# A change to a kernel

A Trainium2 kernel in raw Bass. Each change is traced through the code before it is run; then its result is given, and at the end why.

## The inputs

From the reference program:

~~~python
D_MODEL = 1024
BATCH = 1
SEQ = 256
DEPTH = 1
HEAD_DIM = 64
HEADS_PER_GROUP = 8
ATTN_GROUPS = ((128, 1), (512, 4), (2048, 16))
N_GROUPS = len(ATTN_GROUPS)
N_ATTN_HEADS = N_GROUPS * HEADS_PER_GROUP
ATTN_WIDTH = HEADS_PER_GROUP * HEAD_DIM
QKV_WIDTH = N_GROUPS * 3 * ATTN_WIDTH
BLOCK = 128
POOL_WINDOWS = (2, 4, 8, 16)
POOL_GROUPS = len(POOL_WINDOWS)
POOL_WIDTH = D_MODEL // 2
PGW = POOL_WIDTH // POOL_GROUPS
NUM_BUCKETS = 32
MAX_DISTANCE = 2048
EPS = 1e-6
SPLIT_SIZES = (QKV_WIDTH, ATTN_WIDTH, POOL_WIDTH, POOL_WIDTH, D_MODEL, D_MODEL)
SPLIT_POINTS = (QKV_WIDTH,
                QKV_WIDTH + ATTN_WIDTH,
                QKV_WIDTH + ATTN_WIDTH + POOL_WIDTH,
                QKV_WIDTH + ATTN_WIDTH + 2 * POOL_WIDTH,
                QKV_WIDTH + ATTN_WIDTH + 2 * POOL_WIDTH + D_MODEL)
IN_WIDTH = QKV_WIDTH + ATTN_WIDTH + 2 * POOL_WIDTH + 2 * D_MODEL
DEPTH_2 = 2
GRID_W = 64
CTX_LEN = 256
MIX_HALF = D_MODEL // 2
RET_HEADS = 4
def setup_inputs(seed=0):
    out = dict(first_inputs(seed))
    for name, value in second_inputs(seed + 1).items():
        if name != "x":
            out[name + "_2"] = value
    return out
def setup_inputs(seed=0):
    import zlib
    import numpy as np
    out = dict(_drawn_inputs(seed))
    spreads = {}
    factors = {'norm_g': 3.026,
     'b_ada': 8.0,
     'ev_gla_gk_b_2': 8.0,
     'ev_gla_norm_g_2': 28.425,
     'od_sink_2': 35.451}
    for name, (base, spread) in spreads.items():
        noise = np.random.default_rng([zlib.crc32(name.encode()), seed]).standard_normal(out[name].shape)
        drawn = base * np.exp(spread * noise) if base else spread * noise
        out[name] = __import__('jax').numpy.asarray(drawn.astype(out[name].dtype))
    for name, factor in factors.items():
        out[name] = (out[name] * factor).astype(out[name].dtype)
    return out
~~~

## The kernel

This version passes the check below. Parts that the changes do not touch are left out, as marked.

~~~python
import math
from contextlib import ExitStack
import numpy as np
import concourse.bass as bass
from concourse import mybir
P = 128
D = 1024
KT = D // P
S = 256
NT = S // P
HEADS, HD, GROUPS = 8, 64, 3
DILS = (1, 4, 16)
# ... lines 13 to 24 left out
RAW, SPL, LEAD, GSP, GSA, GSB = 2, 4, 3, 8, 3, 2
# ... lines 26 to 91 left out
def build(nc, a, out, cst, at, keep, scratch):
# ... lines 93 to 95 left out
    with ctx:
# ... lines 97 to 101 left out
        def sb(name, shape, dt=f32, where=ctx):
            return where.enter_context(nc.sbuf_tensor(name, shape, dt))
# ... lines 104 to 129 left out
        with ExitStack() as e:
            graw_a = [sb(f"graw_a{i}", [P, 2, 512], where=e) for i in range(GSA)]
        strip_b = sb("strip_b", [P, 2, GROUPS, 256], f32r, A)
        sb("beside_strip", [P, GSA * 1024 - 2 * GROUPS * 256], where=A)
# ... lines 134 to 156 left out
            poolM = sb("poolM", [P, 4, NT, S], where=e)
        with ExitStack() as e:
            gaT, gpT = [sb(n, [P, KT, S], where=e) for n in ("gaT", "gpT")]
        mg_hi, mg_lo = [sb(n, [P, KT, S], f32r, A) for n in ("mg_hi", "mg_lo")]
        with ExitStack() as e:
            sb("beside_line", [P, 1536], where=e)
            pre = [sb(f"pre{i}", [P, 2, 512], where=e) for i in range(GSP)]
        with ExitStack() as e:
            qT = sb("qT", [P, GROUPS, 4, S], where=e)
            kT = sb("kT", [P, GROUPS, 4, S], where=e)
            vR = sb("vR", [P, GROUPS, NT, 512], where=e)
            prob.append(sb("prob1", [P, 768], where=e))
            anti_r = sb("anti_r", [P, P], f32r, e)
        with ExitStack() as e:
            with ExitStack() as e2:
                at_hi, at_lo = [sb(n, [P, 4, S], f32r, e2) for n in ("at_hi", "at_lo")]
            crow = sb("crow", [P, 2, D], where=e)
            grow_a = sb("grow_a", [P, D], where=e)
            frow = sb("frow", [P, D], where=e)
            tmpa = sb("tmpa", [P, NT, D], where=e)
        mg_sum = flat(tmpa)
        A.close()
        T = 2 * S
        B = ExitStack()
        graw_both = sb("graw_b", [P, GSB, 2, 512], where=B)
        graw_b = [graw_both[:, i] for i in range(GSB)]
        lrow = graw_both.rearrange("p i a b -> p i (a b)")
        sb("shift_a", [P, 16], where=B)
        a_hi, a_lo = [sb(n, [P, KT, T], f32r, B) for n in ("a_hi", "a_lo")]
        sb("shift_tr", [P, 16], where=B)
        trB = [sb(f"trB{i}", [P, T], where=B) for i in range(2)]
        with ExitStack() as e:
            gy = sb("gy", [P, 4, D], where=e)
            vv = sb("vv", [P, 4, 512], where=e)
            qd = sb("qd", [P, 4, T], where=e)
            with ExitStack() as e2:
                grow_ev = sb("grow_ev", [P, 2, D], where=e2)
            ki = sb("ki", [P, 4, T], where=e)
            kir = sb("kir", [P, 4, P], where=e)
            with ExitStack() as e2:
                la = sb("la", [P, 4, 512], where=e2)
            kv = sb("kv", [P, 8, DV], where=e)
            sp = [sb(f"sp{i}", [P, 8, DV], where=e) for i in range(2)]
            dec = sb("dec", [P, 4, 8], where=e)
            lgam = sb("lgam", [P, 12], where=e)
            ssq = sb("ssq", [P, 3, 4, 8], where=e)
            ex = [sb(f"ex{i}", [P, T], where=e) for i in range(2)]
            with ExitStack() as e2:
                lrT = sb("lrT", [2 * RANK + 1, T], where=e2)
                gkw = sb("gkw", [2 * RANK + 1, 2 * RH * DK], where=e2)
            sc = [sb(f"sc{i}", [P, 4, P], where=e) for i in range(2)]
            sc2 = sb("sc2", [P, 4, P], where=e)
        with ExitStack() as e:
            Y = sb("Y", [P, 4, D], where=e)
            bns = sb("bns", [P, 4, 4, 6], where=e)
# ... lines 212 to 218 stand in the diff
                sq_ = sb("sq", [P, T], where=e2)
                gtmp = sb("gtmp", [P, T], where=e2)
            grow = {2: grow_ev[:, 0:1, :], 3: grow_ev[:, 1:2, :], 4: Y[:, 2:4, :], 5: Y[:, 0:2, :], 6: Y[:, 2:4, :]}
            krow = Y[:, 0:2, :].rearrange("p i (m h c n) -> p (i m) h c n", m=2, h=KVH, c=2)
            qrow = Y[:, 2:4, :]
            v_hi, v_lo = [sb(n, [P, 4, UC], f32r, e) for n in ("v_hi", "v_lo")]
            q_both = sb("q_both", [P, QH, S], f32r, e)
            k_hi, k_lo = [sb(n, [P, KVH, T], f32r, e) for n in ("k_hi", "k_lo")]
            eye_r = sb("eye_r", [P, P], f32r, e)
            edge_r = sb("edge_r", [P, NT * P], f32r, e)
            wst = sb("wst", [P, 2, 7, 2], where=e)
            prob1 = [sb(f"wprob{i}", [P, T], where=e) for i in range(3)]
            pT_hi, pT_lo = [flat(a_lo)[:, i * 2048:(i + 1) * 2048].rearrange("p (b g q) -> p b g q", b=4, g=4) for i in range(2)]
            o_hi, o_lo = [flat(a_hi)[:, i * 2048:(i + 1) * 2048].rearrange("p (k n) -> p k n", k=KT) for i in range(2)]
            sink, nsink = stat[:, 44:60], stat[:, 24:40]
            prob1.append(Y[:, 2, 0:T])
            diag = [Y[:, 3, 2 * P * i:2 * P * (i + 1)].rearrange("p (e q) -> p e q", e=2) for i in range(2)]
        X_BANK = [bank[b] for b in (4, 4, 5, 5, 2, 2, 3, 3)]
        LINE_BANK = [bank[b] for b in (6, 4, 5)]
        R = [cres[:, i, :] for i in range(2)] + [xres[:, i, :] for i in range(2)]
        trh = [trB[i // 2][:, (i % 2) * S:(i % 2 + 1) * S] for i in range(4)]
        half_m = [flat(t)[:, 0:KT * S].rearrange("p (k n) -> p k n", k=KT) for t in (m_hi, m_lo)]
        B.close()
        def bf(w, n):
            return w[:, 0:n].bitcast(f32)
        def block(w, k0, kt, c0, cols):
            return w[k0:k0 + kt * P, c0:c0 + cols].rearrange("(k p) n -> p k n", p=P)
        units = []
        def add(w, c0, cols, banks, kt=KT, k0=0):
            units.append((block(w, k0, kt, c0, cols), kt, cols, banks))
        w_in = a["w_in"][0]
        ATT = GROUPS * 3 * 512
        for c0 in (ATT + 512, ATT + 768, ATT + 1024, ATT + 1280):
            add(w_in, c0, UC, 1)
        for c0 in range(0, ATT + 512, UC):
            add(w_in, c0, UC, 1)
        for c0 in range(ATT + 1536, W_IN, UC):
            add(w_in, c0, UC, 1)
        for w in ("w_pool_br", "w_attn_br"):
            for c0 in (0, 512):
# ... lines 259 to 265 stand in the diff
        for c0 in (1536, 1792, 2048, 2304, 2560, 2816, 1024, 0, 256, 512, 1280, 768):
            add(ev, c0, UC, 2)
        U_EVO = len(units)
        for c0 in range(0, D, UC):
            add(a["ev_w_out_2"][0], c0, UC, 2)
        U_M0 = len(units)
        for r in range(4):
            for j in range(4):
                add(a["mlp_w1_2"][0], 1024 * r + UC * j, UC, 2)
            for j in range(4):
                add(a["mlp_w2_2"][0], UC * j, UC, 2, k0=1024 * r)
        U_QKV = len(units)
        qkv = a["od_w_qkv_2"][0]
        add(qkv, D, UC, 2)
        add(qkv, D + UC, UC, 2)
        for c0 in range(0, D, UC):
            add(qkv, c0, UC, 1)
        U_OD = len(units)
        for c0 in range(0, D, UC):
            add(a["od_w_out_2"][0], c0, UC, 1)
        U_M1 = len(units)
        for r in range(4):
            for j in range(4):
                add(a["mlp_w1_2"][1], 1024 * r + UC * j, UC, 1)
            for j in range(4):
                add(a["mlp_w2_2"][1], UC * j, UC, 1, k0=1024 * r)
        before = [0]
        for un in units:
            before.append(before[-1] + un[3])
        freed = [before[u + 1] for u in range(len(units))]
        place = {}
        def in_halves(u0, n):
            for j in range(n):
                for s in range(2):
                    place[u0 + j, s] = before[u0] + n * s + j
                freed[u0 + j] = before[u0] + n + j + 1
        U_LAST = U_M0 + 28
        place[36, 0] = before[36]
        in_halves(U_EV, 4)
        in_halves(U_EVO, 4)
        in_halves(U_M0, 3)
        in_halves(U_LAST, 4)
        in_halves(U_QKV, 2)
        vblocks = [(a["w_ada"][0], 4 * n, n, [(0, 4 * n)]) for n in range(6)]
        M0, M0C, M1, M1C = 24, 72, 120, 168
        PRE_Q = 16
        vblocks += [(a["w_mod_2"][0], 24 + 4 * n, n, [(1, M0 + 4 * n), (2, M0C + 4 * n)]) for n in range(12)]
        vblocks += [(a["w_mod_2"][1], 72 + 4 * n, n,
                     [(1, M1 + 4 * n)] + ([(2, M1C + 4 * n)] if n < 4 else [])) for n in range(12)]
        Q_B = PRE_Q + U_GATES
        def vslot(q):
            return pre[q % GSP] if q < PRE_Q else graw_a[(q - PRE_Q) % GSA] if q < Q_B else graw_b[q % GSB]
        steps = [(h2, qt) for h2 in range(HEADS // 2) for qt in range(NT)]
        A_BANK = ((2, 3), (4, 5))
        def rounds(n, e=0, j=0):
            return 6 * (n // 2) + 2 * (n % 2) + e * (n % 2 + 1) + j
# ... lines 322 to 361 left out
        graw_full = [sem(f"graw_full{i}") for i in range(GSA + GSB)]
# ... lines 363 to 366 left out
        vsum, red_done, mod_done = sem("vsum"), sem("red_done"), sem("mod_done")
        filled = sem("filled")
        tr_full, tr_tmp, tr_hi, tr_lo = sem("tr_full"), sem("tr_tmp"), sem("tr_hi"), sem("tr_lo")
        vchain = sem("vector_chain")
        vec_t, vec_c, cvec_done = sem("vec_t"), sem("vec_c"), sem("cvec_done")
        line_mm, line_done, line_out, strip_full = sem("line_mm"), sem("line_done"), sem("line_out"), [sem("strip_full0"), sem("strip_full1")]
        sq_sum, root, x_scaled = sem("sq_sum"), sem("root"), sem("x_scaled")
        mz_part = sem("mz_part")
        pool_mm, pool_ev, mz_tmp = sem("pool_mm"), sem("pool_ev"), sem("mz_tmp")
# ... lines 376 to 401 left out
        def gfull(q):
            if q < PRE_Q:
                return pre_full[q % GSP], 16 * (q // GSP + 1)
            if q < Q_B:
                return graw_full[(q - PRE_Q) % GSA], 16 * ((q - PRE_Q) // GSA + 1)
            return graw_full[GSA + q % GSB], 16 * ((q - Q_B) // GSB + 1)
        def load_quarter(eng, q):
            w, _b, n, _v = vblocks[q // 4]
            if q < PRE_Q:
                if q >= GSP:
                    eng.wait_ge(gemv_done, q - GSP + 1)
            else:
                ring = GSA if q < Q_B else GSB
                if q >= PRE_Q + ring:
# ... lines 416 to 418 left out
        def _(sp_):
# ... lines 420 to 428 left out
            for q in range(PRE_Q):
# ... lines 430 to 443 left out
                sp_.dma_start(lgam[64 * d:64 * d + 64, 0:4],
                              bass.AP(tensor=th.tensor, offset=th.offset + 4 * d, ap=[[0, 64], [1, 4]])).then_inc(load_th, 16)
            for u in range(39, U_EVO):
                load(u)
            for u in range(U_EVO, U_EVO + LEAD + 1):
                load(u)
            def ln_rows(l, s):
                for i, v in enumerate((a["ln_g_2"], a["ln_b_2"])):
                    sp_.dma_start(lrow[:, i, :], bass.AP(tensor=v.tensor, offset=v.offset + (2 * l + s) * D,
                                                         ap=[[0, P], [1, D]])).then_inc(load_ln, 16)
            sp_.wait_ge(o_mm, 2 * RH)
            sp_.dma_start(cres[:, :, :], a["ctx_2"][0].rearrange("(m p) n -> p m n", p=P)).then_inc(load_cr, 16)
            sp_.wait_ge(gemv_done, U_Q)
            ln_rows(0, 0)
            for u in range(U_EVO + LEAD + 1, U_M0):
                load(u)
            def mlp_loads(l, u0):
                with sp_.Fori(0, 4) as r:
                    for j in range(8):
                        u = u0 + j
                        w = a["mlp_w1_2"][l][:, bass.ds(r * 1024 + UC * j, UC)] if j < 4 else \
                            a["mlp_w2_2"][l][bass.ds(r * 1024, 1024), UC * (j - 4):UC * (j - 3)]
                        sp_.wait_ge(lo_done, at_(u - RAW + 1, r, 8))
                        sp_.dma_start(raw[u % RAW][:, :].rearrange("p (k n) -> p k n", k=KT),
                                      w.rearrange("(k p) n -> p k n", p=P)).then_inc(raw_full[u % RAW], 16)
            mlp_loads(0, U_M0)
            for u in range(U_QKV, U_QKV + LEAD + 1):
                load(u)
            sp_.wait_ge(vsum, 64)
            ln_rows(0, 1)
            sk = a["od_sink_2"]
            sp_.dma_start(sink, bass.AP(tensor=sk.tensor, offset=sk.offset, ap=[[0, P], [1, QH]])).then_inc(load_sk, 16)
            for u in range(U_QKV + LEAD + 1, U_M1):
                load(u)
            sp_.wait_ge(res_mul, RES[2])
            ln_rows(1, 0)
            mlp_loads(1, U_M1)
            sp_.wait_ge(res_mul, RES[3])
            ln_rows(1, 1)
            for m in range(NT):
                sp_.wait_ge(res_mul, RES[3] + 2 * (m + 1))
                sp_.dma_start(out[0, m * P:(m + 1) * P, :], xres[:, m, :]).then_inc(out_done, 16)
            sp_.wait_ge(out_done, 16 * NT)
            sp_.wait_ge(line_out, 16)
        @block_.gpsimd
        def _(pool):
            pool.memset(cwide[:, :, :], 0.0).then_inc(filled, 1)
            pool.memset(cwide2[:, :, :], 0.0).then_inc(filled, 1)
            pool.memset(ones[:, :], 1.0).then_inc(filled, 1)
            pool.memset(relb, 1.0).then_inc(filled, 1)
            pool.memset(stat[:, 40:41], EPS_RMS).then_inc(filled, 1)
            pool.memset(stat[:, 41:42], EPS_LN).then_inc(filled, 1)
            pool.wait_ge(filled, FILLS)
            def load_q(q):
                load_quarter(pool, q)
# ... lines 499 to 514 stand in the diff
                if h2:
                    pool.wait_ge(at_s, 4 * h2 - 1 + e)
                elif e:
                    pool.wait_ge(gemv_done, Q_B)
                pool.dma_start(strip[e][:, :, :, :],
                               bass.AP(tensor=parts.tensor, offset=parts.offset + h * 2 * GROUPS * 384,
                                       ap=[[1, P], [GROUPS * 384, 2], [384, GROUPS], [1, 256]])).then_inc(strip_full[e], 16)
            pool.wait_ge(at_s, 2 * len(steps))
            pool.wait_ge(at_pv, rounds(len(steps)))
            fg = a["final_g"]
            pool.dma_start(frow[:, :], bass.AP(tensor=fg.tensor, offset=fg.offset, ap=[[0, P], [1, D]])).then_inc(load_f, 16)
            pool.memset(gkw[:, :], 0.0).then_inc(filled, 1)
            pool.memset(lrT[:, :], 1.0).then_inc(filled, 1)
            for q in range(Q_B, U_Q):
                load_q(q)
            done = Count()
            def residual(k, tiles):
                pool.wait_ge(load_ln, 32 * (k + 1))
                if k % 2 == 0:
                    pool.tensor_scalar(lrow[:, :, :], lrow[:, :, :], ALPHA, None, ALU.mult).then_inc(res_mul, 1)
                    pool.wait_ge(res_mul, done.up())
                for i in tiles:
                    normalised(pool, LN_CALL[k] + (i // 2 if k < 2 else 0), i)
                    dst = R[i if k < 2 else i + 2]
                    pool.tensor_tensor(dst, Y[:, i, :], lrow[:, 0, :], ALU.mult).then_inc(res_mul, 1)
                    pool.wait_ge(res_mul, done.up())
                    pool.tensor_tensor(dst, dst, lrow[:, 1, :], ALU.add).then_inc(res_mul, 1)
                    done.up()
            residual(0, range(4))
            pool.wait_ge(res_mul, RES[1])
            def loop_loads(r, later):
                for j in range(8):
                    c = r * 1024 + 512 * (4 + j // 4) + (1024 if later else 0)
                    if later or j >= GSB:
                        pool.wait_ge(vsum, at_(2 * (j - 1) + (16 if later else 0), r, 16))
                    w = a["w_mod_2"][1][(j % 4) * 256:(j % 4) * 256 + 256, bass.ds(c, 512)]
                    pool.dma_start(vslot(U_Q + j)[:, :, :], w.rearrange("(k p) n -> p k n", p=P)).then_inc(gfull(U_Q + j)[0], 16)
            loop_loads(0, False)
            with pool.Fori(0, 3) as r:
                loop_loads(r, True)
            residual(1, (2, 3))
            for n in range(PAIRS):
                pool.wait_ge(wa_rc, n + 1)
                if n >= 2:
                    pool.wait_ge(wa_t, 2 * n - 2)
                pool.tensor_tensor(diag[n % 2], spread(ident, [[0, 2], [1, P]]), spread(wst[:, n % 2, 6, :], [[1, 2], [0, P]]),
                                   ALU.mult).then_inc(wa_n, 1)
            residual(2, range(2))
            residual(3, range(2))
            assert done.n == RES[4]
        @block_.tensor
        def _(pe):
            def col_unit(u, hi, lo, T, b, part=(0, 9)):
                _, kt, cols, banks = units[u]
                wh, wl = [w[u % SPL][:, 0:kt * cols].rearrange("p (k n) -> p k n", k=kt) for w in (whi, wlo)]
                pe.wait_ge(lo_done, u + 1)
# ... lines 571 to 626 left out
            def turn_rows(rows):
                for k in range(KT):
# ... lines 629 to 631 left out
                    mm.then_inc(tr_full, 1)
# ... lines 633 to 636 left out
            def second_half(u0, call, hi, lo, blocks):
# ... lines 638 to 641 left out
                pe.wait_ge(mod_done, blocks)
# ... lines 643 to 659 left out
            def gemv(q):
# ... lines 661 to 665 left out
                if r == 0 and n >= 11:
                    pe.wait_ge(mod_done, n)
# ... lines 668 to 676 left out
            def gemv_turn(n):
# ... lines 678 to 681 left out
                if n >= 4:
                    pe.wait_ge(mod_done, n)
# ... lines 684 to 686 left out
                                          const("sel")[:, 2 * v0:2 * v0 + 2 * nv], start=True, stop=True)
                mm.then_inc(red_done, 1)
            gq = [PRE_Q]
            def quarters(n):
                for _ in range(n):
                    gemv(gq[0])
                    gq[0] += 1
            pe.wait_ge(cvec_done, 1)
            for q in range(3):
                gemv(q)
            pe.wait_ge(load_v, 16 * 11)
            nc.tensor.transpose(bank[6][:, 0:NROWS], vrow, ident[0:NROWS, 0:NROWS])
            nc.tensor.transpose(bank[6][:, P:P + NBIAS], brow, ident[0:NBIAS, 0:NBIAS]).then_inc(vec_t, 1)
            for q in range(3, 5):
                gemv(q)
            pe.wait_ge(vec_c, 1)
            gemv_turn(0)
            for q in range(5, 9):
                gemv(q)
            gemv_turn(1)
            pe.wait_ge(x_scaled, 1)
            for k in range(KT):
                for i in range(NT):
                    mm = nc.tensor.transpose(X_BANK[k][:, (k % 2) * S + i * P:(k % 2) * S + (i + 1) * P],
                                             xrow[:, i, k * P:(k + 1) * P], ident)
                mm.then_inc(tr_full, 1)
            pe.wait_ge(load_w, 32)
            pe.wait_ge(filled, FILLS)
            for q in range(9, PRE_Q):
                gemv(q)
                if q == 13:
                    gemv_turn(2)
            gemv_turn(3)
            def distance_line(g):
                nc.tensor.matmul(LINE_BANK[g][0:HEADS, 0:384], relb[:, g * HEADS:(g + 1) * HEADS], hot[:, g, :],
                                 start=True, stop=True).then_inc(line_mm, 1)
            pe.wait_ge(mod_done, 4)
            distance_line(0)
            pe.wait_ge(lo_done, 1)
            wh, wl = [w[0][:, :].rearrange("p (k n) -> p k n", k=KT) for w in (whi, wlo)]
            for k in range(KT):
                pe.wait_ge(tr_lo, k + 1)
                for m in range(NT):
                    ms = slice(m * P, (m + 1) * P)
                    for j, (w, x) in enumerate(((wh, h_hi), (wl, h_hi), (wh, h_lo))):
                        mm = nc.tensor.matmul(bank[0][:, m * UC:(m + 1) * UC], x[:, k, ms], w[:, k, :],
                                              skip_group_check=True, start=(k == 0 and j == 0 and m == 0),
                                              stop=(k == KT - 1 and j == 2))
            mm.then_inc(tile_done, 1)
            for u in range(U_GATES):
                if u == 0:
                    distance_line(1)
                    distance_line(2)
                elif u == 1 or (u >= 4 and (u - 4) % 6 in (4, 5) and u < 22) or u >= 22:
                    row_unit(u, h_hi, h_lo, range(NT), before[u])
# ... lines 742 to 752 stand in the diff
                            mm = nc.tensor.matmul(bank[4 + g // 2][:, (g % 2) * S:(g % 2 + 1) * S],
                                                  u_row[:, s, g * P:(g + 1) * P], poolM[:, g, s, :],
                                                  start=(s == 0), stop=(s == NT - 1))
                        if g % 2:
                            mm.then_inc(pool_mm, 1)
                    for g in range(4):
                        pe.wait_ge(pool_ev, g // 2 + 1)
                        mm = nc.tensor.matmul(bank[6 if g < 2 else 4][:, (g % 2) * S:(g % 2 + 1) * S], pw[:, g, :],
                                              trA[g // 2][:, (g % 2) * S:(g % 2 + 1) * S], start=True, stop=True)
                        if g % 2:
                            mm.then_inc(pool_mm, 1)
            pe.wait_ge(mz_tmp, 2)
            pe.wait_ge(load_k, 16)
            gemv_turn(9)
            pe.wait_ge(mod_done, 10)
            all_taken(pe, before[U_GATES])
            pe.wait_ge(anti_done, 1)
            def logits(n):
                h2, qt = steps[n]
                W = P * (qt + 1)
                for e in range(2):
                    if n:
                        pe.wait_ge(at_p, 2 * n - 1 + e)
                    pe.wait_ge(strip_full[e], 16 * (h2 + 1))
                for g in range(GROUPS):
                    for e in range(2):
                        lane = slice(64 * e, 64 * e + 64)
                        o = bank[A_BANK[e][1]][:, 0:W] if qt and g == 2 else bank[A_BANK[e][0]][:, g * W:(g + 1) * W]
                        nc.tensor.matmul(o, qT[lane, g, h2, qt * P:(qt + 1) * P], kT[lane, g, h2, 0:W],
                                         start=(g == 0 or qt * g == 2), stop=False, skip_group_check=True)
                for e in range(2):
                    for v in range(2):
                        if qt:
                            nc.tensor.matmul(bank[A_BANK[e][0]][:, :], anti_r[:, :],
                                             strip[e][:, v, 0:2, :].rearrange("p g w -> p (g w)"),
                                             start=False, stop=(v == 1), skip_group_check=True)
                            mm = nc.tensor.matmul(bank[A_BANK[e][1]][:, 0:W], anti_r[:, :], strip[e][:, v, 2, :],
                                                  start=False, stop=(v == 1), skip_group_check=True)
                        else:
                            mm = nc.tensor.matmul(bank[A_BANK[e][0]][:, 0:GROUPS * P].rearrange("p (g w) -> p g w", g=GROUPS),
                                                  anti_r[:, :], strip[e][:, v, :, P:256],
                                                  start=False, stop=(v == 1), skip_group_check=True)
                    mm.then_inc(at_s, 1)
            def prob_transposes(n, e, j):
                rc = rounds(n, e, j)
                pe.wait_ge(at_p, 2 * n + e + 1)
                if rc:
                    pe.wait_ge(at_pt, rc)
                for b in range(3):
                    blk = 3 * j + b
                    mm = nc.tensor.transpose(bank[6][:, b * P:(b + 1) * P], prob[e][:, blk * P:(blk + 1) * P], ident)
                mm.then_inc(at_t, 1)
            def values(n, e, j):
                h2, qt = steps[n]
                h, rc = 2 * h2 + e, rounds(n, e, j)
# ... lines 808 to 817 left out
            for n, (h2, qt) in enumerate(steps):
# ... lines 819 to 833 left out
                col_unit(U_GATES + n, h_hi, h_lo, S, before[U_GATES + n])
# ... lines 835 to 1095 left out
            def loop_reduce(j, at):
                pe.wait_ge(vsum, at(8 * (j // 3 + 1), 16))
                pe.wait_ge(mod_done, at(22 + j // 3, 2))
# ... lines 1099 to 1220 left out
        def _(act):
# ... lines 1222 to 1230 left out
                act.wait_ge(tile_done, b + 1)
                return bank[bk(b)]
            for name, rows, src in (("c_2", 8, a["c_2"]), ("c_ctx", 8, a["c_ctx_2"]),
                                    ("norm_g", 8, a["norm_g"]), ("pool_scale", 4, a["pool_scale"]),
                                    ("ln_g", 32, a["ln_g_2"]), ("ln_b", 32, a["ln_b_2"]), ("final_g", 8, a["final_g"]),
                                    ("gla_g", 1, a["ev_gla_norm_g_2"])):
                v = bass.AP(tensor=src.tensor, offset=src.offset, ap=[[P, rows], [1, P]])
                act.dma_start(vrow[ROWS[name]:ROWS[name] + rows, :], v).then_inc(load_v, 16)
            for r0, rows, src in ((0, 24, a["b_ada"][0]), (24, 48, a["b_mod_2"][0]), (72, 48, a["b_mod_2"][1])):
                v = bass.AP(tensor=src.tensor, offset=src.offset, ap=[[P, rows], [1, P]])
                act.dma_start(brow[r0:r0 + rows, :], v).then_inc(load_v, 16)
            act.dma_start(hot[:, :, :], cst[0:BUCKETS + 1, at["hot"][0]:at["hot"][0] + GROUPS * 384]
                          .rearrange("p (g w) -> p g w", g=GROUPS)).then_inc(load_w, 16)
            act.wait_ge(filled, FILLS)
            act.dma_start(relb[0:BUCKETS, :], a["rel_bias"]).then_inc(load_w, 16)
            act.wait_ge(load_x, 16)
            for m in range(NT):
                nc.scalar.activation(flat(za), xres[:, m, :], ACT.Square, accum_out=stat[:, m:m + 1]).then_inc(sq_sum, 1)
                act.wait_ge(sq_sum, m + 1)
            act.wait_ge(vec_c, 3)
            nc.scalar.activation(stat[:, 2:4], stat[:, 0:2], ACT.Sqrt, bias=stat[:, 40:41], scale=1.0 / D).then_inc(root, 1)
            def gemv_take(n):
                act.wait_ge(gemv_done, 4 * n + 4)
                if n >= 2:
                    act.wait_ge(red_done, n - 1)
                nc.scalar.activation(acc[:, (n % 2) * 256:(n % 2 + 1) * 256], bank[1 + 6 * (n % 2) if n < 4 else 7][:, 0:256],
                                     ACT.Copy).then_inc(gemv_row, 1)
            gemv_take(0)
            c0 = ROWS["c_2"]
            nc.scalar.activation(cvec[:, 1:3, :], vecT[:, c0:c0 + 16].rearrange("p (a b) -> p a b", a=2), ACT.Silu)\
                .then_inc(cvec_done, 1)
            nc.scalar.activation(cwide2[:, :, 1:3].rearrange("p k v -> p v k"),
                                 vecT[:, c0:c0 + 16].rearrange("p (a b) -> p a b", a=2), ACT.Silu).then_inc(cvec_done, 1)
            gemv_take(1)
            split_hi(0)
            gemv_take(2)
            gemv_take(3)
            act.wait_ge(tr_full, KT)
            act.wait_ge(aff_done, 1)
            for k in range(KT):
                if k >= 4:
                    act.wait_ge(tr_lo, k - 3)
                nc.scalar.activation(tr4[k % 4], X_BANK[k][:, (k % 2) * S:(k % 2 + 1) * S], ACT.Identity,
                                     bias=mod[:, k:k + 1], scale=aff[:, 0, k:k + 1]).then_inc(tr_tmp, 1)
            split_hi(1)
            split_hi(2)
            for u in range(U_GATES):
                split_hi(u + LEAD)
                if u and u % 4 == 0:
                    gemv_take(3 + u // 4)
                b = before[u]
                src = take(b)[:, :].rearrange("p (m n) -> p m n", m=2)
                if u < 2:
                    dst, f, kw = u_row[:, :, u * UC:(u + 1) * UC], ACT.Copy, {}
                elif u < 4:
# ... lines 1286 to 1291 stand in the diff
                        continue
                    else:
                        dst, f, kw = vR[:, g, :, (j - 4) * UC:(j - 3) * UC], ACT.Copy, {}
# ... lines 1295 to 1301 stand in the diff
                    act.wait_ge(mz_tmp, 2)
                    nc.scalar.activation(flat(mz_hi), flat(u_row), ACT.Copy).then_inc(mz_part, 1)
            gemv_take(9)
            def gate_unit(i):
                b = before[U_GATES + i]
                dst = gaT if i < 4 else gpT
                nc.scalar.activation(dst[:, 2 * (i % 4):2 * (i % 4) + 2, :],
                                     take(b)[:, :].rearrange("p (m n) -> p m n", m=2), ACT.Sigmoid).then_inc(free[bk(b)], 1)
            for n, (h2, qt) in enumerate(steps):
                W = P * (qt + 1)
                for e in range(2):
                    c = 8 + 8 * e
                    act.wait_ge(at_mx, 2 * n + e + 1)
                    if n:
                        act.wait_ge(at_t, rounds(n - 1, e + 1))
                    last = nc.scalar.activation(prob[e][:, 0:(3 - qt) * W], bank[A_BANK[e][0]][:, 0:(3 - qt) * W], ACT.Exp,
                                                bias=stat[:, c + 2:c + 3], accum_out=stat[:, c + 4:c + 5])
                    if qt:
                        last = nc.scalar.activation(prob[e][:, 2 * W:3 * W], bank[A_BANK[e][1]][:, 0:W], ACT.Exp,
                                                    bias=stat[:, c + 2:c + 3], accum_out=stat[:, c + 5:c + 6])
                    last.then_inc(at_p, 1)
                if n:
                    gate_unit(n - 1)
                split_hi(U_GATES + n + LEAD)
            gate_unit(7)
            act.wait_ge(load_k, 16)
            split_hi(35)
            for i in range(2):
                act.wait_ge(za_t, i + 1)
                nc.scalar.activation(flat(at_hi)[:, 512 * i:512 * i + 512], bank[4 + i][:, :], ACT.Copy).then_inc(at_high, 1)
            split_hi(36)
            split_hi(37)
            for i in range(4):
                act.wait_ge(merged, i + 1)
                fs = slice(512 * i, 512 * i + 512)
                nc.scalar.activation(flat(mg_hi)[:, fs], mg_sum[:, fs], ACT.Copy).then_inc(merged_hi, 1)
                if i == 1:
                    split_hi(38)
            act.wait_ge(tile_done, before[36])
            act.dma_start(crow[:, :, :], a["ctx_2"][0].rearrange("(m p) n -> p m n", p=P)).then_inc(load_ctx, 16)
            def affine_rows(t0, c0, scale, shift):
                def high(k):
                    act.wait_ge(tr_tmp, t0 + k + 1)
                    nc.scalar.activation(a_hi[:, k, c0:c0 + S], trh[k % 4], ACT.Copy).then_inc(tr_hi, 1)
                for k in range(KT):
                    act.wait_ge(tr_full, t0 + (k | 1) + 1)
                    if k >= 4:
                        act.wait_ge(tr_lo, t0 + k - 3)
                    nc.scalar.activation(trh[k % 4], bank[4 + k // 2][:, (k % 2) * S:(k % 2 + 1) * S], ACT.Identity,
                                         bias=shift(k), scale=scale(k)).then_inc(tr_tmp, 1)
                    if k:
                        high(k - 1)
                high(KT - 1)
            split_hi(39)
            split_hi(40)
# ... lines 1357 to 1716 left out
        def _(dve):
# ... lines 1718 to 1731 left out
            def take(b):
                dve.wait_ge(tile_done, b + 1)
                return bank[bk(b)]
            def take_mod(n):
                dve.wait_ge(red_done, n + 1)
                b0 = vblocks[n][1]
                b, c0 = (7, 256) if n >= 10 else (6, 0)
                for i, (_cv, col) in enumerate(vblocks[n][3]):
                    last = nc.vector.tensor_tensor(mod[:, col:col + 4], bank[b][:, c0 + 4 * i:c0 + 4 * i + 4], biasT[:, b0:b0 + 4], ALU.add)
                last.then_inc(mod_done, 1)
            dve.wait_ge(filled, FILLS)
            dve.wait_ge(vec_t, 1)
            nc.vector.tensor_copy(cwide[:, :, 0], bank[6][:, 0:8])
            nc.vector.tensor_copy(cvec[:, 0, :], bank[6][:, 0:8]).then_inc(cvec_done, 1)
            dve.wait_ge(vec_t, 2)
            link(nc.vector.tensor_copy(vecT[:, :], bank[6][:, 0:NROWS]))
            nc.vector.tensor_copy(biasT[:, :], bank[6][:, P:P + NBIAS])
            g0 = ROWS["norm_g"]
            nc.vector.tensor_copy(aff[:, 0, :], vecT[:, g0:g0 + KT]).then_inc(vec_c, 1)
            dve.wait_ge(vec_c, 1)
            dve.wait_ge(filled, FILLS)
            nc.vector.tensor_copy(stat[:, 42:43], stat[:, 40:41]).then_inc(vec_c, 2)
            dve.wait_ge(root, 1)
            link(nc.vector.reciprocal(stat[:, 4:6], stat[:, 2:4]))
            for m in range(NT):
                last = nc.vector.tensor_scalar(xrow[:, m, :], xres[:, m, :], stat[:, 4 + m:5 + m], None, ALU.mult)
            last.then_inc(x_scaled, 1)
            split_lo(0)
            dve.wait_ge(red_done, PRE_Q // 4)
            nc.vector.tensor_tensor(mod[:, 0:16], bank[6][:, 256:272], biasT[:, 0:16], ALU.add).then_inc(mod_done, 4)
            dve.wait_ge(mod_done, 4)
            nc.vector.scalar_tensor_tensor(out=aff[:, 0, :], in0=mod[:, 8:16], scalar=1.0, in1=aff[:, 0, :],
                                           op0=ALU.add, op1=ALU.mult).then_inc(aff_done, 1)
            def first_low(k):
                dve.wait_ge(tr_hi, k + 1)
                nc.vector.tensor_tensor(h_lo[:, k, :], tr4[k % 4], h_hi[:, k, :].bitcast(f32), ALU.subtract).then_inc(tr_lo, 1)
            for k in range(KT):
                dve.wait_ge(tr_tmp, k + 1)
                nc.vector.tensor_copy(h_hi[:, k, :], tr4[k % 4]).then_inc(tr_hi, 1)
                if k:
                    first_low(k - 1)
            first_low(KT - 1)
            split_lo(1)
            split_lo(2)
            for g in range(GROUPS):
                dve.wait_ge(line_mm, g + 1)
                link(nc.vector.tensor_copy(line[:, 0, g, :], LINE_BANK[g][0:HEADS, 0:384]))
                nc.vector.tensor_tensor(line[:, 1, g, :], LINE_BANK[g][0:HEADS, 0:384], line[:, 0, g, :].bitcast(f32),
                                        ALU.subtract).then_inc(line_done, 1)
            for u in range(U_GATES):
                split_lo(u + LEAD)
                b = before[u]
                if 4 <= u < 22 and (u - 4) % 6 in (2, 3):
                    g, j = divmod(u - 4, 6)
                    nc.vector.tensor_copy(kT[:, g, 2 * j - 4:2 * j - 2, :], take(b)[:, :].rearrange("p (m n) -> p m n", m=2))\
# ... lines 1787 to 1793 stand in the diff
                        dve.wait_ge(pool_mm, 3 + g // 2)
                        last = nc.vector.scalar_tensor_tensor(
                            out=flat(u_row)[:, g * S:(g + 1) * S], in0=bank[6 if g < 2 else 4][:, (g % 2) * S:(g % 2 + 1) * S],
                            scalar=vecT[:, s0 + g:s0 + g + 1], in1=zpT[:, g, :], op0=ALU.mult, op1=ALU.mult)
                        if g % 2:
                            last.then_inc(mz_tmp, 1)
                    dve.wait_ge(mz_part, 1)
                    nc.vector.tensor_tensor(flat(mz_lo), flat(u_row), flat(mz_hi).bitcast(f32), ALU.subtract).then_inc(mz_part, 1)
            def maximum(n, e):
                qt, c = steps[n][1], 8 + 8 * e
                W = P * (qt + 1)
                dve.wait_ge(at_s, 2 * n + e + 1)
                last = nc.vector.tensor_reduce(stat[:, c:c + 1], bank[A_BANK[e][0]][:, 0:(3 - qt) * W], AX.X, ALU.max)
                if qt:
                    last = nc.vector.tensor_reduce(stat[:, c + 1:c + 2], bank[A_BANK[e][1]][:, 0:W], AX.X, ALU.max)
                link(last)
                nc.vector.tensor_scalar(stat[:, c + 2:c + 3], stat[:, c:c + 1], stat[:, c + qt:c + qt + 1], -1.0, ALU.max, ALU.mult)\
                    .then_inc(at_mx, 1)
            dve.wait_ge(load_k, 16)
            nc.vector.tensor_copy(anti_r[:, :], anti).then_inc(anti_done, 1)
            take_mod(9)
            maximum(0, 0)
            maximum(0, 1)
            for n, (h2, qt) in enumerate(steps):
                for e in range(2):
                    for j in range(qt + 1):
                        rc = rounds(n, e, j)
                        dve.wait_ge(at_t, rc + 1)
                        if rc >= 2:
                            dve.wait_ge(at_pv, rc - 1)
                        nc.vector.tensor_copy(probT[rc % 2][:, 0:3, :], bank[6][:, 0:384].rearrange("p (b q) -> p b q", b=3))\
                            .then_inc(at_pt, 1)
                for e in range(2):
                    c = 8 + 8 * e
                    if qt:
                        link(nc.vector.tensor_tensor(stat[:, c + 6:c + 7], stat[:, c + 4:c + 5], stat[:, c + 5:c + 6], ALU.add))
                    last = nc.vector.reciprocal(stat[:, c + 7:c + 8], stat[:, c + 6:c + 7] if qt else stat[:, c + 4:c + 5])
                link(last)
                if n + 1 < len(steps):
                    maximum(n + 1, 0)
                    maximum(n + 1, 1)
                dve.wait_ge(at_pv, rounds(n + 1))
                for e in range(2):
                    z = za[:, qt, (2 * h2 + e) * HD:(2 * h2 + e + 1) * HD]
                    nc.vector.scalar_tensor_tensor(out=z, in0=bank[7][:, e * HD:(e + 1) * HD], scalar=stat[:, 15 + 8 * e:16 + 8 * e],
                                                   in1=z, op0=ALU.mult, op1=ALU.mult).then_inc(at_z, 1)
                split_lo(U_GATES + n + LEAD)
            dve.wait_ge(load_k, 16)
            def branch(u, t):
                for i in range(2):
                    b = before[u] + i
                    part = flat(t)[:, (2 * (u % 2) + i) * 512:(2 * (u % 2) + i + 1) * 512]
                    nc.vector.tensor_tensor(part, take(b)[:, :], part, ALU.mult).then_inc(free[bk(b)], 1)
            def low_merged(i):
                dve.wait_ge(merged_hi, i + 1)
# ... lines 1849 to 2124 left out
            dve.wait_ge(mod_done, 19)
# ... lines 2126 to 2160 left out
            def take_loop_mod(n, at, r):
# ... lines 2162 to 2164 left out
                nc.vector.tensor_tensor(mod[:, bass.ds(o + c[0], 4)], bank[7][:, 0:4], biasT[:, bass.ds(o + c[1], 4)], ALU.add)\
                    .then_inc(mod_done, 1)
# ... lines 2167 to 2380 left out
~~~

## The check

Each version is built for the chip and then run in the instruction-level simulator with its race detector on. The run must end, and the outputs must be finite and agree with the reference within bounds. A version can fail by a data race, a semaphore race, a deadlock, NaN or inf, wrong values, a read of memory that it has not written, or a refusal by the build. The simulator fills memory that was never written with NaN and refuses most reads of bytes that still belong to an earlier tile.

## Change 1, to the kernel above

~~~diff
--- before.py
+++ after.py
@@ -212,7 +212,7 @@
             bna = sb("bna", [P, 4, 8], where=e)
             with ExitStack() as e2:
                 cres = sb("cres", [P, 2, D], where=e2)
-                sb("shift_m", [P, 16], where=e2)
+                sb("shift_m", [P, 112], where=e2)
                 m_hi, m_lo = [sb(n, [P, KT, T], f32r, e2) for n in ("m_hi", "m_lo")]
                 sb("shift_relu", [P, 16], where=e2)
                 rel_ = sb("relu", [P, T], where=e2)
@@ -259,7 +259,7 @@
                 add(a[w][0], c0, 512, 2, kt=4)
         for c0 in range(0, D, UC):
             add(a["w_out"][0], c0, UC, 1)
-        U_GATES, U_BR = 24, 32
+        U_GATES, U_BR, U_POOL = 24, 32, 7
         U_EV = len(units)
         ev = a["ev_w_in_2"][0]
         add(ev, EV_IN - 2 * RANK, 2 * RANK, 2)
@@ -499,16 +499,18 @@
             pool.wait_ge(gemv_done, 13)
             for q in range(PRE_Q, PRE_Q + GSA):
                 load_q(q)
+            load_q(PRE_Q + GSA)
             pool.wait_ge(line_done, 3)
             pool.dma_start(parts.rearrange("h (v g w) -> h v g w", v=2, g=GROUPS), line[:, :, :, :]).then_inc(line_out, 16)
             pool.dma_start(C[:, P + 6:keep], cst[:, P + 6:keep]).then_inc(load_k, 16)
-            pool.wait_ge(tr_full, KT)
+            for q in range(PRE_Q + GSA + 1, PRE_Q + GSA + 3):
+                load_q(q)
             pool.wait_ge(line_mm, 3)
             pool.wait_ge(line_out, 16)
             pool.dma_start(poolM[:, :, :, :], cst[:, at["pool"][0]:at["pool"][0] + at["pool"][1]]
                            .rearrange("p (g s t) -> p g s t", g=4, s=NT)).then_inc(load_f, 16)
             pool.dma_start(pw, a["pool_w"][0].rearrange("g c e -> c g e")).then_inc(load_f, 16)
-            for u in range(GSA, U_GATES):
+            for u in range(GSA + 3, U_GATES):
                 load_q(PRE_Q + u)
             for h in range(HEADS):
                 h2, e = divmod(h, 2)
@@ -742,11 +744,14 @@
                 else:
                     col_unit(u, h_hi, h_lo, S, before[u])
                 if u >= 4 and u % 4 == 0:
+                    if u > U_POOL:
+                        pe.wait_ge(mz_tmp, 1)
                     gemv_turn(3 + u // 4)
                 quarters(1 if u < 22 else 2 if u == 22 else 0)
-                if u == 3:
+                if u == U_POOL:
                     pe.wait_ge(load_f, 32)
                     pe.wait_ge(line_done, 3)
+                    pe.wait_ge(mod_done, 5)
                     all_taken(pe, 2)
                     for g in range(4):
                         for s in range(NT):
@@ -1286,6 +1291,8 @@
                     dst, f, kw = zpT[:, 2 * (u - 2):2 * (u - 1), :], ACT.Silu, {}
                 elif u < 22:
                     g, j = divmod(u - 4, 6)
+                    if u == 4:
+                        act.wait_ge(line_out, 16)
                     if j < 2:
                         dst, f, kw = qT[:, g, 2 * j:2 * j + 2, :], ACT.Copy, {"scale": HD ** -0.5}
                     elif j < 4:
@@ -1295,7 +1302,7 @@
                 else:
                     dst, f, kw = za[:, :, (u - 22) * UC:(u - 21) * UC], ACT.Silu, {}
                 nc.scalar.activation(dst, src, f, **kw).then_inc(free[bk(b)], 1)
-                if u == 3:
+                if u == U_POOL:
                     for g in range(2):
                         act.wait_ge(pool_mm, g + 1)
                         nc.scalar.activation(trA[g], bank[4 + g][:, :], ACT.Copy).then_inc(pool_ev, 1)
@@ -1787,7 +1794,7 @@
                         .then_inc(free[bk(b)], 1)
                 if u >= 5 and u % 4 == 1:
                     take_mod(3 + u // 4)
-                if u == 3:
+                if u == U_POOL:
                     all_taken(dve, 4)
                     s0 = ROWS["pool_scale"]
                     for g in range(4):
~~~

### Trace

1. The diff, hunk by hunk.
 a. `shift_m` grows from 16 to 112 columns: 96 × 4 = 384 bytes per partition more, which moves `m_hi`, `m_lo` and what follows them in that stack.
 b. `U_POOL = 7` is a new Python constant.
 c. The gpsimd queue: `load_q(19)` moves before the line DMA, and q = 20 and 21 move before the pool-matrix DMA. The wait `tr_full, KT` is removed. The final load loop starts at `GSA + 3`.
 d. PE: the pool block moves from u == 3 to u == 7, with a new wait `mod_done, 5`. `gemv_turn` at u = 8, 12, … gets a new wait `mz_tmp, 1`. Banks 4, 5 and 6 are involved.
 e. ACT: a new wait `line_out, 16` at u == 4.
 f. ACT: the block that drains `pool_mm`, increments `pool_ev` and writes `mz_hi` is now keyed on u == 7.
 g. DVE: the block producing `mz_tmp` and `mz_lo` is now keyed on u == 7.

2. `shift_m`. Growth is 384 bytes and many allocations are left out, so the total cannot be formed. The views `half_m` and `flat(m_hi)` are built from the handles, so they move with the tensors. Nothing printed takes an absolute address there.

3. Gpsimd queue. Does loading q = 19 before the line DMA stall it? With `GSA = 3`, q = 19 reuses the slot of q = 16, which PE consumes in `quarters(1)` at u = 0. In that same trip PE runs `distance_line(1)` and `distance_line(2)` before the quarter, and DVE's `line_done` loop sits ahead of its unit loop. PE at u = 1 and 2 needs q = 17 and 18, both issued before. No circle forms. Then q = 20 and 21 need q = 17 and 18 consumed, at u = 1 and 2. PE uses q = 19 at u = 3, 20 at u = 4, 21 at u = 5. Next come poolM and `pw`, then q = 22, 23, …, needing q = 19 and 20 consumed (u = 3, 4). PE's wait `load_f, 32` at u = 7 comes after its quarter 23, and both pool DMAs were issued ahead of q = 22. Met.

4. Removed `tr_full, KT`. Does poolM now land on bytes PE still reads? The kept `line_mm, 3` is incremented by matmuls that PE issues after the `X_BANK` transposes, and the Trainium skill (TensorE page) states that matmuls start and complete in program order. So `line_mm` at 3 implies those transposes are done. What else shares poolM's bytes is in left-out lines.

5. PE's new wait `mod_done, 5`. The bank 6 user before the pool block is `gemv_turn(4)` at u = 4. It needs ACT's `gemv_take(4)` at u = 4, which waits `gemv_done, 20`: q = 16..19 are consumed at u = 0..3, giving 20. DVE's `take_mod(4)` runs at u = 5 (`5 % 4 == 1`, 3 + 1 = 4) and raises `mod_done` from 4 to 5. So the wait is met, and it protects bank 6 from the pool output overwriting unread modulation sums.

6. PE's new wait `mz_tmp, 1` at u = 8. DVE increments `mz_tmp` once g = 1 has read bank 6. That closes the reverse hazard, provided DVE's block runs, which depends on `pool_mm` reaching 3.

7. PE's block at u = 7. The first four groups write banks 4 and 5 and raise `pool_mm` to 1 (after g = 1) and 2 (after g = 3). Then `pe.wait_ge(pool_ev, g // 2 + 1)` asks for 1 at g = 0. Who increments `pool_ev`? Only ACT: `nc.scalar.activation(trA[g], bank[4 + g][:, :], ACT.Copy).then_inc(pool_ev, 1)`, under `if u == U_POOL:`.

8. Is that ACT block reached at u = 7? ACT's trip goes: `split_hi(10)`; no `gemv_take` since 7 % 4 = 3; `b = before[7]`; `take(b)`; then the branches. u < 2 no, u < 4 no, u < 22 yes: `g, j = divmod(u - 4, 6)` with u − 4 = 3 gives g = 0, j = 3. `if j < 2` is false; `elif j < 4:` is true, and its body is `continue`. The hunk ends at `elif j < 4:` and the next printed line is `continue`, followed by `else: dst, f, kw = vR…`, so the pairing is unambiguous.

9. Does the `continue` skip the pool block? The block is at the indentation of `nc.scalar.activation(dst, src, f, **kw)`, after it, inside the body of `for u in range(U_GATES)`. `continue` goes on to u = 8 and emits nothing of it. At the old value u = 3 the branch was `elif u < 4`, which falls through to the block. DVE confirms that unit 7 is its own: `(u - 4) % 6 in (2, 3)` holds, so DVE copies `kT`, and DVE has no `continue` there, so its pool block does run.

10. Consequence in the emitted program. ACT never issues the two `trA` copies, the wait `mz_tmp, 2`, or the `mz_hi` copy with `mz_part`. No other printed line increments `pool_ev`. ACT lines after this loop are partly left out, but ACT cannot get to them: at u = 8 it issues `split_hi(11)` and `gemv_take(5)`, whose `gemv_done, 24` is met by quarter 23, and then waits `tile_done` for unit 8. PE would issue unit 8 only after the pool block.

11. The state reached. PE stands at `pool_ev >= 1` with `pool_ev` = 0. DVE at u = 7 stands at `pool_mm, 3` with `pool_mm` = 2, since counts 3 and 4 come from the second group of matmuls. ACT stands at unit 8's `tile_done`. Gpsimd's later loads wait on gemv counts PE does not reach. No engine can move another, on any schedule.

12. The ACT wait `line_out, 16` at u = 4: the line DMA was queued behind `line_done, 3`, which needs only PE's u = 0 trip and DVE work ahead of its unit loop. It is met, and adds no stall.

13. Weighing. The bank 6 guards, the load reorder and the removed wait all hold on the printed lines. The decisive fact is that unit 7 belongs to DVE, so ACT's `continue` drops the pool block. PE's wait on `pool_ev` has no increment, which is certain on every order. Forecast: a hang, during unit 7 or reported by whichever check sees the unsatisfiable wait first.

Verdict before the run: it deadlocks (chance of passing: 2 in 100).

### Result

The version deadlocked.

~~~text
DeadlockException: Deadlock detected!
simulate(): machine quiescent with 27 timeline(s) still parked — deadlock:
  The program has branches, so an instruction said to be still to come may never run.
  Core 0: PE is stuck at I-1342 (Matmult, kernel.py:765): pool_e
~~~

## Trying a fix

Steps 7 to 11 found it: the message stops PE at a Matmult, I-1342, and its cut name `pool_e` fits the wait on `pool_ev`. `U_POOL` must name a unit whose ACT trip avoids `continue`; 5 (`j` = 1) does, after `gemv_turn(4)` and still later than unit 3.

~~~diff
--- before.py
+++ after.py
@@ -260,5 +260,5 @@
         for c0 in range(0, D, UC):
             add(a["w_out"][0], c0, UC, 1)
-        U_GATES, U_BR, U_POOL = 24, 32, 7
+        U_GATES, U_BR, U_POOL = 24, 32, 5
         U_EV = len(units)
         ev = a["ev_w_in_2"][0]
~~~

At unit 5 ACT copies into `qT`, falls through to the pool block and raises `pool_ev` twice. DVE runs `take_mod(4)` before its own block, so `mod_done` reaches 5; PE needs only quarters up to 21, loaded ahead of `poolM`. The `mz_tmp` guard still precedes `gemv_turn(5)`. The remaining risk is a left-out overlap: `qT` writes of units 4 and 5 now precede the pool reads, and `shift_m` takes 384 bytes more. A pass is likely. Chance of passing: 80 in 100.

The patched version passed the check.

The run confirms that the constant was at fault: the patch cures the hang, adds no wait and keeps every hunk, giving up two units of the delay. The constant is not the only place to mend it: ACT's branch could be rewritten so that its trip at unit 7 reaches the block, which was not run. The overlap named in the forecast concerned left-out lines. A pass does not prove each wait needed; the patched version was not run on a chip.

## Why change 1 failed

A wait can be met only by an increment that the program contains; one behind a `continue` that is taken in its trip is never emitted. This follows from how the Python loop builds ACT's program. Before the change, u == 3 took `elif u < 4`, which falls through to the block. A chip would hang too, as the instructions are absent; the hang page of the Trainium skill names unsatisfiable semaphore waits as a usual cause.

The trace in hindsight. Steps 7 to 11 decided it: unit 7 gives (0, 3), and the block is lost to ACT alone.

The counts of steps 5 and 10 hold when recounted: quarters 16 to 19 bring `gemv_done` to 20, quarter 23 brings it to 24, and `take_mod(4)` raises `mod_done` to 5.

The result settles where PE stops. Step 2's space total and what shares the bytes of `poolM` in step 4 rest on left-out lines; the patched version keeps those edits and passes, though the run tests none of them alone. For the guard of step 5, unit 5 is still late enough, as DVE runs `take_mod(4)` ahead of its pool block in that trip. No second fault showed.

To carry over. When a block keyed on a loop index moves to another index, run each engine's branches at the new index: a `continue` taken ahead of the block on one engine removes its increments while the other engines keep their waits.
